# Float32 transformer block with two attention branches, MLP, embedding and pooling mixer

A Trainium2 kernel in Tile, and a series of changes to it. Each change is traced through the code, then its result is given.

The kernel's projections split their float32 operands into high and low F32R parts and multiply with three matmuls, high by high, high by low and low by high. Weight units are loaded in order by `w_dma`, split by `w_split` on the Scalar, Vector and GpSimd engines, and freed by `w_drop`; pages come from a pool of 44 slots, half pages from one of 12, and PSUM banks from one of 8. Attention is a list of 32 `Swa` and 32 `Fox` units whose stages `s0` to `s3` a step loop runs at the lags in `LAGS`, while `feed` mixes in projection work from `fillers`. Gates, attention outputs and other intermediates go to DRAM tiles and are loaded back for the later phases. `defer` and `tick` set where an instruction stands in the code order; the framework derives the semaphore waits from the reads and writes of each tile.

## The inputs

The reference program's inputs, by name, type and shape:

~~~text
x: float32 [1, 1024, 1024]
p: float32 [1, 1, 1024, 256]
g_mix: float32 [1, 1024]
w_in: float32 [1, 1024, 4360]
b_forget: float32 [1, 8]
swa_sinks: float32 [1, 8]
w_br_swa: float32 [1, 512, 1024]
w_br_fox: float32 [1, 512, 1024]
w_mix_out: float32 [1, 1024, 1024]
g_mlp: float32 [1, 1024]
w_ff1: float32 [1, 1024, 4096]
w_ff2: float32 [1, 4096, 1024]
g_ple: float32 [1, 1024]
w_ple_gate: float32 [1, 1024, 1024]
w_ple_proj: float32 [1, 256, 1024]
g_final: float32 [1024]
norm_w_2: float32 [1, 1024]
pool_in_w_2: float32 [1, 1024, 2048]
pool_group_w_2: float32 [1, 4, 256, 256]
pool_group_b_2: float32 [1, 4, 256]
pool_scale_2: float32 [1, 1024]
pool_out_w_2: float32 [1, 1024, 1024]
gla_in_w_2: float32 [0, 1024, 3088]
gla_gk_w_2: float32 [0, 16, 512]
gla_gk_b_2: float32 [0, 512]
gla_head_norm_w_2: float32 [0, 256]
gla_out_w_2: float32 [0, 1024, 1024]
final_norm_w_2: float32 [1024]
~~~

## The kernel

This version passes the check below. Parts that the changes do not touch are left out, as marked.

~~~python
from contextlib import ExitStack
from itertools import chain
import numpy as np
import concourse.bass as bass
import concourse.tile as tile
from concourse import mybir
from concourse._compat import with_exitstack
F32 = mybir.dt.float32
F32R = mybir.dt.float32r
ACTF = mybir.ActivationFunctionType
ALU = mybir.AluOpType
P = 128
S = 1024
D = 1024
KT = D // P
HD = 64
HEADS = 8
DFF = 4096
CH = 4
NCHUNK = DFF // (CH * P)
EPS = 1e-6
BIG = 3.0e38
PAGES = 44
NT2 = 12
IN_ORDER = [("s", 2), ("s", 3)]
# ... lines 26 to 29 left out
class Pending:
    def __init__(self):
        self.seqs = []
    def defer(self, *steps):
        self.seqs.append(list(steps))
    def tick(self):
        for seq in list(self.seqs):
            seq.pop(0)()
            if not seq:
                self.seqs.remove(seq)
    def flush(self):
        while self.seqs:
            self.tick()
@with_exitstack
def block_kernel(ctx: ExitStack, tc: tile.TileContext, a: dict):
    nc = tc.nc
    pg = ctx.enter_context(tc.tile_pool(name="pg", bufs=PAGES))
    t2p = ctx.enter_context(tc.tile_pool(name="t2p", bufs=NT2))
    cst = ctx.enter_context(tc.tile_pool(name="cst", bufs=1))
    sm = ctx.enter_context(tc.tile_pool(name="sm", bufs=8))
    dmp = ctx.enter_context(tc.tile_pool(name="dmp", bufs=2))
    psp = ctx.enter_context(tc.tile_pool(name="psp", bufs=8, space=bass.MemoryType.PSUM))
    drm = ctx.enter_context(tc.tile_pool(name="drm", bufs=1, space=bass.MemoryType.DRAM))
    ctx.enter_context(tc.manual_schedule())
    uid = [0]
    def nop():
        pass
    def nm(s):
        uid[0] += 1
        return f"{s}_{uid[0]}"
    def page(dt=F32, name="pg"):
        return pg.tile([P, 1024], dt, tag="pg", name=nm(name))
    def half(dt=F32, name="t2"):
        return t2p.tile([P, 512], dt, tag="t2", name=nm(name))
    def bank(name="ps"):
        return psp.tile([P, 512], F32, tag="ps", name=nm(name))
    def small(n, name="sm"):
        return sm.tile([P, n], F32, tag=f"sm{n}", name=nm(name))
    def f32(ap):
        return ap.bitcast(F32)
    V, A, G, T = nc.vector, nc.scalar, nc.gpsimd, nc.tensor
    pend = Pending()
    defer, tick = pend.defer, pend.tick
    def mm(out, lhsT, rhs, start, stop):
        T.matmul(out, lhsT=lhsT, rhs=rhs, start=start, stop=stop)
    def load(out, in_):
        nc.sync.dma_start(out=out, in_=in_)
    def store(out, in_):
        defer(nop, nop, nop, lambda: nc.sync.dma_start(out=out, in_=in_))
    def const(name, shape):
        t = cst.tile(shape, F32, name=name)
        load(t, a[name])
        return t
    units = []
    def add_units(name, n):
        first = len(units)
        for i in range(n):
            units.append(a[name][i])
        return list(range(first, first + n))
    U_first = add_units("w_first", 4)
    U_in = add_units("w_in", 30)
    U_plep = add_units("w_plep", 2)
    U_bra = add_units("w_bra", 4)
    U_brb = add_units("w_brb", 4)
    U_mix = add_units("w_mix", 8)
    U_ff1, U_ff2 = [], []
    for c in range(NCHUNK):
        for i in range(CH):
            U_ff1.append(len(units))
            units.append(a["w_ff1"][c * CH + i])
        for i in range(CH):
            U_ff2.append(len(units))
            units.append(a["w_ff2"][c * CH + i])
    U_pleg = add_units("w_pleg", 8)
    U_pin, U_grp = [], []
    for i in range(16):
        U_pin.append(len(units))
        units.append(a["w_pin"][i])
        if i in (3, 11):
            U_grp.append(len(units))
            units.append(a["w_grp"][len(U_grp) - 1])
    U_pout = add_units("w_pout", 8)
    raw, hi_t, lo_t = {}, {}, {}
    ptr = {"dma": 0, "split": 0}
    pool_share = {"n": 0}
    fast = U_first + U_ff2[:CH] + U_pin[:3] + U_grp
    def w_dma(i):
        while ptr["dma"] <= min(i, len(units) - 1):
            j = ptr["dma"]
            raw[j] = page(F32, "wr")
            load(raw[j], units[j])
            ptr["dma"] += 1
    def w_lo(j):
        pool_share["n"] += 1
        eng = V if pool_share["n"] % 3 == 0 or j in fast else G
        eng.tensor_tensor(out=lo_t[j], in0=raw.pop(j), in1=f32(hi_t[j]), op=ALU.subtract)
    def w_split(j, now=False):
        hi_t[j] = page(F32R, "wh")
        lo_t[j] = page(F32R, "wl")
        def s_hi():
            A.copy(out=hi_t[j], in_=raw[j])
        def s_lo():
            w_lo(j)
        if now:
            s_hi()
            s_lo()
        else:
            defer(s_hi, s_lo)
    def w_ahead(split_to, dma_to, now=False):
        w_dma(max(dma_to, split_to))
        while ptr["split"] <= min(split_to, len(units) - 1):
            w_split(ptr["split"], now)
            ptr["split"] += 1
    def w_need(i):
        w_ahead(i, i, now=True)
        while i in raw:
            tick()
        return hi_t[i], lo_t[i]
    def w_drop(i):
        del hi_t[i], lo_t[i]
    ones = cst.tile([P, P], F32, name="ones")
    G.memset(ones, 1.0)
    mhalf = cst.tile([P, 1], F32, name="mhalf")
    G.memset(mhalf, -0.5)
    A.activation(out=small(1, "warm"), in_=mhalf, func=ACTF.Square)
    gmix = const("g_mix", [P, KT])
    xT, uh, ul = {}, {}, {}
    def prep_x(k):
        uh[k], ul[k] = page(F32R, "uh"), page(F32R, "ul")
        for c in ([slice(0, 512), slice(512, 1024)] if k == 0 else [slice(0, 1024)]):
            A.activation(out=uh[k][:, c], in_=xT[k][:, c], func=ACTF.Identity, scale=gmix[:, k:k + 1])
            V.scalar_tensor_tensor(out=ul[k][:, c], in0=xT[k][:, c], scalar=gmix[:, k:k + 1], in1=f32(uh[k][:, c]),
                                   op0=ALU.mult, op1=ALU.subtract)
    def sq_x(k):
        A.activation(out=xT[k], in_=xT[k], func=ACTF.Square)
        if k:
            V.tensor_tensor(out=xT[0], in0=xT[0], in1=xT[k], op=ALU.add)
            del xT[k]
    raw[0], xT[0] = page(F32, "wr"), page(F32, "xT")
    ptr["dma"] = 1
    for t, src in ((xT[0], a["xT"][0]), (raw[0], units[0])):
        load(t[:, 0:512], src[:, 0:512])
    load(xT[0][:, 512:1024], a["xT"][0][:, 512:1024])
    load(raw[0][:, 512:1024], units[0][:, 512:1024])
    for k in range(1, KT):
        if k % 2 == 0:
            w_dma(k // 2)
        xT[k] = page(F32, "xT")
        load(xT[k], a["xT"][k])
    ident = const("ident", [P, P])
    tri = const("tri", [P, P])
    wf_raw = half(F32, "wfr")
    load(wf_raw[:, 0:64], a["w_f"])
    wf = page(F32R, "wf")
    wfv = wf.rearrange("p (k c) -> p k c", k=KT)
    def prep_forget():
        G.memset(f32(wf), 0.0)
        rv = wf_raw[:, 0:64].rearrange("p (k c) -> p k c", k=KT)
        A.copy(out=wfv[:, :, 0:8], in_=rv)
        V.tensor_tensor(out=wfv[:, :, 8:16], in0=rv, in1=f32(wfv[:, :, 0:8]), op=ALU.subtract)
    bfor = const("b_forget", [P, HEADS])
    sink = const("sinks", [P, HEADS])
    cmask = const("cmask", [P, P])
    poolb = const("pool_b", [P, KT])
    pools = const("pool_s", [P, KT])
    rcnt = const("rcnt", [P, 64])
    def rsqrt_mean(ss, r=None):
        n = ss.shape[1]
        t = small(n, "rt")
        V.tensor_scalar(out=t, in0=ss, scalar1=1.0 / D, scalar2=EPS, op0=ALU.mult, op1=ALU.add)
        r = small(n, "rr") if r is None else r
        G.tensor_tensor(out=r, in0=t, in1=mhalf.to_broadcast([P, n]), op=ALU.pow)
        return r
    grp_ps = [[bank("g0") for _ in range(2)] for _ in range(3)]
    def first_cols(k, m):
        c = slice((k % 2) * 512 + m * P, (k % 2) * 512 + (m + 1) * P)
        return hi_t[k // 2][:, c], lo_t[k // 2][:, c]
    r_b = page(F32, "r_b")
    r1 = cst.tile([P, KT], F32, name="r1")
    def root_x():
        ps = bank("ss")
        for t in range(KT):
            mm(ps[:, t:t + 1], xT[0][:, t * P:(t + 1) * P], ones[:, 0:1], True, True)
        rsqrt_mean(ps[:, 0:KT], r1)
        xT.clear()
    def spread(r, dst, hf):
        ps = bank("rb")
        for j in range(4):
            t = hf * 4 + j
            T.matmul(ps[:, j * P:(j + 1) * P], lhsT=r[:, t:t + 1].to_broadcast([P, P]), rhs=ident, start=True, stop=True)
        V.tensor_copy(out=dst[:, hf * 512:(hf + 1) * 512], in_=ps)
    hi_t[0], lo_t[0] = page(F32R, "wh"), page(F32R, "wl")
    ptr["split"] = 1
# ... lines 223 to 249 left out
    def act_pairs(h):
        return [(uh[k][:, h * 512:(h + 1) * 512], ul[k][:, h * 512:(h + 1) * 512]) for k in range(KT)]
    def ws_half(ps, wts, acts):
        n = len(wts)
        for k in range(n):
            (wh, wl), (xh, xl) = wts[k], acts[k]
            mm(ps, wh, xh, k == 0, False)
            mm(ps, wh, xl, False, False)
            mm(ps, wl, xh, False, k == n - 1)
            yield 0.65
# ... lines 260 to 270 left out
    def drive(gen):
        for _ in gen:
            tick()
    def w_cols(u, nk=KT, c=P):
        hv = hi_t[u].rearrange("p (k c) -> p k c", k=nk)
        lv = lo_t[u].rearrange("p (k c) -> p k c", k=nk)
        return lambda m: [(hv[:, k, m * P:(m + 1) * P], lv[:, k, m * P:(m + 1) * P]) for k in range(nk)]
    def as_rows(ps, acts, wts):
        n = len(acts)
        for k in range(n):
# ... lines 281 to 287 left out
            yield 1.3
    def split_page(src, n=1, name="sp"):
        h, l = page(F32R, name + "h"), page(F32R, name + "l")
        A.copy(out=h, in_=src)
        V.tensor_tensor(out=l, in0=src, in1=f32(h), op=ALU.subtract)
        return h, l
    HS = [slice(0, 64), slice(64, 128)]
# ... lines 295 to 298 left out
        def s_hi():
            for hd in range(2):
                A.copy(out=tiles[hd][HS[hd], c], in_=t[HS[hd]])
        def s_lo():
            for hd in range(2):
                V.tensor_tensor(out=tiles[hd][HS[1 - hd], c], in0=t[HS[hd]],
                                in1=f32(tiles[hd][HS[hd], c]), op=ALU.subtract)
        return s_hi, s_lo
    def evac_q(ps, hf, tiles):
        defer(*evac_qk(ps, hf, -(HD ** -0.5), tiles))
    def evac_k(ps, hf, X, Y):
        s_hi, s_lo = evac_qk(ps, hf, 1.0, X)
        c = slice(hf * 512, (hf + 1) * 512)
        def s_swap():
            for hd in range(2):
                for i in range(2):
                    nc.sync.dma_start(out=f32(Y[hd][HS[i], c]), in_=f32(X[hd][HS[1 - i], c]))
        defer(s_hi, s_lo, s_swap)
    def evac_v(ps, hf):
        t = half(F32, "vT")
        c = slice(hf * 512, (hf + 1) * 512)
        V.tensor_tensor(out=t, in0=ps, in1=r_b[:, c], op=ALU.mult)
        return t
# ... lines 322 to 327 left out
        def s_hi():
            A.copy(out=dst[:, :, 0:HD], in_=src)
        def s_lo():
            V.tensor_tensor(out=dst[:, :, HD:P], in0=src, in1=f32(dst[:, :, 0:HD]), op=ALU.subtract)
# ... lines 332 to 338 left out
    def ev_first():
        for h in range(2):
            evac_k(grp_ps[0][h], h, swa["X"], swa["Y"])
        yield 0.0
        swaQ[0] = [page(F32R, "qS") for _ in range(2)]
        for h in range(2):
            evac_q(grp_ps[2][h], h, swaQ[0])
            yield 0.0
        for h in range(2):
            vts.append(evac_v(grp_ps[1][h], h))
            yield 0.0
        grp_ps.clear()
    done = set()
    c_dram = drm.tile([HEADS, S], F32, name="c_dram")
    oa_dram = drm.tile([4, P, 1024], F32, name="oa_dram")
    ob_dram = drm.tile([4, P, 1024], F32, name="ob_dram")
    def rest(n):
        for _ in range(n):
            yield 0.0
    def gen_forget():
# ... lines 359 to 374 left out
        yield 0.9
        two = half(F32, "f2")
        V.tensor_copy(out=two[:, 0:P], in_=ps[:, 0:P])
        tv = two[:, 0:P].rearrange("p (t c) -> p t c", t=KT)
        w = half(F32, "fw")
        y, e, s, s2, q, L = (w[:, i * 64:(i + 1) * 64] for i in range(6))
        V.tensor_tensor(out=y.rearrange("p (t c) -> p t c", t=KT), in0=tv[:, :, 0:8], in1=tv[:, :, 8:16], op=ALU.add)
        V.tensor_tensor(out=y.rearrange("p (t c) -> p t c", t=KT), in0=y.rearrange("p (t c) -> p t c", t=KT),
                        in1=bfor.unsqueeze(1).to_broadcast([P, KT, HEADS]), op=ALU.add)
        V.tensor_scalar(out=e, in0=y, scalar1=-1.0, scalar2=None, op0=ALU.mult)
        yield 0.0
# ... lines 386 to 388 left out
        yield 0.0
        V.tensor_scalar(out=s, in0=e, scalar1=2.0, scalar2=None, op0=ALU.add)
        yield 0.0
        V.reciprocal(out=s, in_=s)
# ... lines 393 to 397 left out
        V.tensor_scalar(out=q, in0=s2, scalar1=2.0 / 19.0, scalar2=None, op0=ALU.mult)
        yield 0.0
        for i in range(8, 0, -1):
            V.scalar_tensor_tensor(out=q, in0=q, scalar=2.0 / (2 * i + 1), in1=s2, op0=ALU.add, op1=ALU.mult)
            yield 0.0
        V.scalar_tensor_tensor(out=q, in0=q, scalar=2.0, in1=s, op0=ALU.add, op1=ALU.mult)
        yield 0.0
        V.scalar_tensor_tensor(out=L, in0=y, scalar=0.0, in1=q, op0=ALU.min, op1=ALU.subtract)
        yield 0.0
        yield from rest(8)
        ps = bank("cs")
        T.matmul(ps[:, 0:64], lhsT=tri, rhs=L, start=True, stop=False)
        for t in range(KT - 1):
            n = KT - 1 - t
            T.matmul(ps[:, (t + 1) * 8:64].rearrange("p (n h) -> p n h", n=n), lhsT=ones,
                     rhs=L[:, t * 8:(t + 1) * 8].unsqueeze(1).to_broadcast([P, n, HEADS]), start=False, stop=t == KT - 2)
        cc = half(F32, "cc")[:, 0:64]
        V.tensor_copy(out=cc.rearrange("p (h t) -> p h t", h=HEADS), in_=ps[:, 0:64].rearrange("p (t h) -> p h t", h=HEADS))
        yield from rest(4)
        ps = bank("ct")
        T.transpose(ps[0:64, 0:P], cc, ident)
        ct = half(F32, "ct")
        V.tensor_copy(out=ct[0:64, 0:P], in_=ps[0:64, 0:P])
        nc.sync.dma_start(out=c_dram.rearrange("h (t s) -> (h t) s", t=KT), in_=ct[0:64, 0:P])
        yield 0.1
    def gen_proj(u, evac):
        i = None if u is None else U_in[IN_ORDER.index(u)]
        if i is not None:
            w_need(i)
            w_ahead(i, i + 2)
            wts = w_cols(i)(0)
        else:
            wts = [first_cols(k, 3) for k in range(KT)]
            w_ahead(U_in[0], U_in[0] + 1)
        for hf in range(2):
            ps = bank("pj")
            for n, c in enumerate(ws_half(ps, wts, act_pairs(hf))):
                if n == 4 and i is not None and (hf == 0 or i == U_in[-1]):
                    w_ahead(i + 1 + hf, i + 2 + hf)
                yield c
            evac(ps, hf)
        if i is not None:
            w_drop(i)
        else:
            for j in U_first:
                w_drop(j)
    pair = {}
    def gen_pair(p):
# ... lines 446 to 448 left out
        def ev_v(ps, hf):
            vt[hf] = evac_v(ps, hf)
        yield from gen_proj(("v", p), ev_v)
        d["Q"] = [page(F32R, "qF") for _ in range(2)]
        n = 0
        for c in gen_proj(("q", p), lambda ps, hf: evac_q(ps, hf, d["Q"])):
            yield c
            n += 1
            if n in (2, 4):
                v_turn(vt[n // 2 - 1], d["V"][n // 2 - 1])
                yield 0.45
        d["X"] = [page(F32R, "kX") for _ in range(2)]
        d["Y"] = [page(F32R, "kY") for _ in range(2)]
        yield from gen_proj(("k", p), lambda ps, hf: evac_k(ps, hf, d["X"], d["Y"]))
    def gen_q(t):
        swaQ[t] = [page(F32R, "qS") for _ in range(2)]
        yield from gen_proj(("s", t) if t > 1 else None, lambda ps, hf: evac_q(ps, hf, swaQ[t]))
    def gen_start():
        side = chain(ev_first(), gen_forget())
        for c in chain(gen_q(1), gen_q(2), gen_q(3), gen_gate(0), gen_gate(1)):
            yield c
            yield next(side, 0.0)
        yield from side
    gate_dram = drm.tile([16, P, S], F32, name="gate_dram")
    def gen_gate(n):
        t = page(F32, "gate")
        def ev(ps, hf):
            c = slice(hf * 512, (hf + 1) * 512)
            V.tensor_tensor(out=t[:, c], in0=ps, in1=r_b[:, c], op=ALU.mult)
            if hf:
                store(gate_dram[n], t)
        yield from gen_proj(("g", n), ev)
    pp_dram = drm.tile([KT, P, D], F32, name="pp_dram")
    pT = []
    def gen_pT(split):
        for k in range(2):
            if split:
                pT[k] = split_page(pT[k], name="pT")
            else:
                pT.append(page(F32, "pT"))
                load(pT[k], a["pT"][k])
            yield 0.0
    oas = {}
    oar = {}
    def fetch_oa(i):
        oar[i] = page(F32, "oar")
        load(oar[i], oa_dram[i])
    def split_oa(i):
        u, hf = divmod(i, 2)
        oas[hf, u] = split_page(oar.pop(i), name="oa")
    def gen_ple():
        acts = pT
        for i in U_plep:
            w_need(i)
        w_ahead(U_plep[-1], U_bra[1])
        wts = [(hi_t[i], lo_t[i]) for i in U_plep]
        for t in range(KT):
            c = slice(t * P, (t + 1) * P)
            if t < 4:
                fetch_oa(t)
            ps = [bank("pp") for _ in range(2)]
            yield from as_rows(ps, [(h_[:, c], l_[:, c]) for h_, l_ in acts], wts)
            o = page(F32, "pp")
            A.copy(out=o[:, 0:512], in_=ps[0])
            V.tensor_copy(out=o[:, 512:1024], in_=ps[1])
            store(pp_dram[t], o)
            if 2 <= t < 6:
                split_oa(t - 2)
            if t >= 2:
                w_ahead(min(U_bra[0] + (t - 2) // 2, U_bra[2]), min(U_bra[1] + (t - 2) // 2, U_bra[3]))
        for i in U_plep:
            w_drop(i)
    negT = [page(F32, "negT") for _ in range(2)]
    swab = half(F32, "swab")
    load(swab[:, 0:256], a["swa_tab"])
    for h in range(HEADS):
        G.tensor_scalar(out=negT[h // 4][:, (h % 4) * 256:(h % 4 + 1) * 256], in0=swab[:, 0:256],
                        scalar1=2.0 ** (-8.0 * (h + 1) / HEADS), scalar2=None, op0=ALU.mult)
    oa = {}
    class Swa:
        LAGS = (0, 1, 3, 6)
        def __init__(self, u, g, n):
            self.u, self.g, self.n = u, g, n
            self.need = "start" if u else None
            self.cost = [0.45, 0.0, 0.45, 0.45]
        def s0(self):
            u, g, n = self.u, self.g, self.n
            base = max(n - 1, 0) * P
            w = 256 if n else P
            ps = bank("s")
            self.S = half(F32, "S")
            self.nm, self.z = small(2, "nm"), small(4, "z")
            for i in range(2):
                q = swaQ[2 * u + i][g][:, n * P:(n + 1) * P]
                o = ps[:, i * 256:(i + 1) * 256]
                mm(o, q, swa["X"][g][:, base:base + 256], True, False)
                mm(o, q, swa["Y"][g][:, base:base + 256], False, True)
            yield 0.45
            for i in range(2):
                h = 4 * g + 2 * u + i
                V.tensor_tensor_reduce(
                    out=self.S[:, i * 256:i * 256 + w], in0=ps[:, i * 256:i * 256 + w],
                    in1=negT[h // 4][:, (h % 4) * 256 + 256 - w:(h % 4 + 1) * 256], scale=1.0,
                    scalar=nsink[:, h:h + 1], op0=ALU.add, op1=ALU.min, accum_out=self.nm[:, i:i + 1])
            h = 4 * g + 2 * u
            V.tensor_tensor(out=self.z[:, 2:4], in0=sink[:, h:h + 2], in1=self.nm, op=ALU.add)
            for i in range(2):
                A.activation(out=self.S[:, i * 256:i * 256 + w], in_=self.S[:, i * 256:i * 256 + w],
                             func=ACTF.Exp, bias=self.nm[:, i:i + 1], scale=-1.0, accum_out=self.z[:, i:i + 1])
            A.activation(out=self.z[:, 2:4], in_=self.z[:, 2:4], func=ACTF.Exp)
        def s1(self):
            w = 256 if self.n else P
            V.tensor_tensor(out=self.z[:, 0:2], in0=self.z[:, 0:2], in1=self.z[:, 2:4], op=ALU.add)
            V.reciprocal(out=self.z[:, 0:2], in_=self.z[:, 0:2])
            sv = self.S.rearrange("p (i s) -> p i s", i=2)[:, :, 0:w]
            G.tensor_tensor(out=sv, in0=sv, in1=self.z[:, 0:2].unsqueeze(2).to_broadcast([P, 2, w]), op=ALU.mult)
            yield 0.0
        def s2(self):
# ... lines 567 to 572 left out
            yield 0.45
            self.ph, self.pl = half(F32R, "ph"), half(F32R, "pl")
            c = slice(0, nk * 256)
            A.copy(out=self.ph[:, c], in_=ps[:, c])
            V.tensor_tensor(out=self.pl[:, c], in0=ps[:, c], in1=f32(self.ph[:, c]), op=ALU.subtract)
        def s3(self):
# ... lines 579 to 587 left out
            yield 0.45
            if (u, n // 4) not in oa:
                oa[u, n // 4] = page(F32, "oa")
            t = half(F32, "ot")
            A.copy(out=t[0:64, 0:256], in_=ps[64:128, 0:256])
            dst = oa[u, n // 4].rearrange("p (t s) -> p t s", t=2)[HS[g], :, (n % 4) * P:(n % 4 + 1) * P]
            V.tensor_tensor(out=dst, in0=ps[0:64, 0:256].rearrange("p (t s) -> p t s", t=2),
                            in1=t[0:64, 0:256].rearrange("p (t s) -> p t s", t=2), op=ALU.add)
            if (u, n, g) == (1, 6, 0):
                fetch_c(0, 0)
            if n % 4 == 3 and g == 1:
                o = oa.pop((u, n // 4))
                store(oa_dram[u * 2 + n // 4], o)
    ob, cb = {}, {}
    def fetch_c(p, hd):
        if (p, hd) not in cb:
            cb[p, hd] = page(F32, "cb")
            load(cb[p, hd], c_dram[2 * p + hd:2 * p + hd + 1].to_broadcast([P, S]))
    class Fox:
        LAGS = (0, 1, 2, 3)
        def __init__(self, p, hd, Gq):
            self.p, self.hd, self.G = p, hd, Gq
            self.need = ("k", p)
            self.L = [256 * Gq + P, 256 * Gq + 2 * P]
            w = sum(sum(self.chunks(n)) for n in self.L) * 0.43 / 512
            self.cost = [w, 0.0, 0.109 * (4 * Gq + 3), 0.43 * (Gq + 1)]
        @staticmethod
        def chunks(n):
            if n <= 512:
                return [max(n, 256)]
            return [n - 256, 256] if n < 768 else [512, n - 512]
        def s0(self):
            p, hd, Gq = self.p, self.hd, self.G
            fetch_c(p, hd)
            if Gq == 2 and p * 2 + hd < 7:
                fetch_c(*divmod(p * 2 + hd + 1, 2))
            B = cb[p, hd]
# ... lines 625 to 631 left out
            for i in range(2):
                n, L = 2 * Gq + i, self.L[i]
                D_ = dmp.tile([P, P], F32, tag="dm", name=nm("dm"))
                G.tensor_tensor(out=D_, in0=B[:, L - P:L], in1=cmask, op=ALU.add)
                St = self.S[i]
                q = d["Q"][hd][:, n * P:(n + 1) * P]
                last, c0 = None, 0
                for w in self.chunks(L):
                    ps = bank("s")
                    mm(ps[:, 0:w], q, d["X"][hd][:, c0:c0 + w], True, False)
                    mm(ps[:, 0:w], q, d["Y"][hd][:, c0:c0 + w], False, True)
                    yield 0.43 * w / 512
                    cuts = [(c0, min(c0 + w, L - P), B), (max(c0, L - P), min(c0 + w, L), None)]
# ... lines 645 to 655 left out
        def s1(self):
            V.reciprocal(out=self.z, in_=self.z)
            for i, L in enumerate(self.L):
                if self.G < 2:
                    V.tensor_scalar(out=self.S[i][:, 0:L], in0=self.S[i][:, 0:L], scalar1=self.z[:, i:i + 1],
                                    scalar2=None, op0=ALU.mult)
                else:
                    G.tensor_tensor(out=self.S[i][:, 0:L], in0=self.S[i][:, 0:L],
                                    in1=self.z[:, i:i + 1].to_broadcast([P, L]), op=ALU.mult)
            yield 0.0
        def s2(self):
            nk = 2 * self.G + 2
            self.ph, self.pl = [], []
            for j0 in range(0, nk, 4):
                self.ph.append(page(F32R, "ph"))
                self.pl.append(page(F32R, "pl"))
                for j in range(j0, min(j0 + 4, nk), 2):
                    ps = bank("t")
# ... lines 674 to 686 left out
        def s3(self):
# ... lines 688 to 690 left out
            for j in range(nk):
# ... lines 692 to 695 left out
                yield 0.215
            if p not in ob:
                ob[p] = page(F32, "ob")
            t = half(F32, "ot")
            A.copy(out=t[0:64, 0:256], in_=ps[64:128, 0:256])
            V.tensor_tensor(out=ob[p][HS[hd], Gq * 256:(Gq + 1) * 256], in0=ps[0:64, 0:256], in1=t[0:64, 0:256],
                            op=ALU.add)
            if hd == 1 and Gq == (0 if p == 3 else 3):
                src = ob.pop(p).rearrange("p (g i c) -> p g i c", i=2, c=P)
                dst = ob_dram[p].rearrange("p (g i c) -> p g i c", i=2, c=P)
                for i in range(2):
                    store(dst[:, :, i], src[:, :, 1 - i])
    attn_units = [Swa(u, g, n) for u in range(2) for n in range(KT) for g in range(2)]
    attn_units += [Fox(p, hd, Gq if (p, hd) != (3, 1) else 3 - Gq) for p in range(4) for hd in range(2) for Gq in range(4)]
    fillers = [("start", gen_start, 60.3)]
    for kind, n in IN_ORDER:
        if kind == "g" and n > 1:
            fillers.append((("g", n), lambda n=n: gen_gate(n), 10.4))
            if n in (12, 14):
                fillers.append((("pT", n), lambda n=n: gen_pT(n == 14), 0.0))
        elif kind == "k":
            fillers.append((("k", n), lambda n=n: gen_pair(n), 32.1))
    fillers.append(("ple", gen_ple, 20.8))
    fstate = {"cum": 0.0, "i": 0, "gen": None}
    def fill_step():
        if fstate["i"] >= len(fillers):
            return False
        if fstate["gen"] is None:
            fstate["gen"] = fillers[fstate["i"]][1]()
        try:
            fstate["cum"] += next(fstate["gen"])
            tick()
        except StopIteration:
            key = fillers[fstate["i"]][0]
            defer(nop, nop, nop, lambda: done.add(key))
            fstate["gen"] = None
            fstate["i"] += 1
        return True
    def fill_until(key):
        while key not in done:
            assert fill_step()
        pend.flush()
    LEAD, TAIL = 18.5, 12.0
    total_fill = sum(f[2] for f in fillers)
    total_attn = sum(sum(x.cost) for x in attn_units)
    def feed(x):
        while fstate["cum"] < LEAD + (total_fill - LEAD - TAIL) * x / total_attn:
            if not fill_step():
                break
    nsink = cst.tile([P, HEADS], F32, name="nsink")
    V.tensor_scalar(out=nsink, in0=sink, scalar1=-1.0, scalar2=None, op0=ALU.mult)
    feed(0.0)
    pend.flush()
    acum = 0.0
    N = len(attn_units)
    for step in range(N + 3):
        for st, lag in ((3, 6), (3, 3), (2, 3), (2, 2), (1, 1), (0, 0)):
            i = step - lag
            if not 0 <= i < N:
                continue
            x = attn_units[i]
            if lag != x.LAGS[st]:
                continue
            if st == 0 and x.need is not None and x.need not in done:
                fill_until(x.need)
            for c in getattr(x, f"s{st}")():
                acum += c
                tick()
                feed(acum)
                if step >= N - 1:
                    fill_step()
    while fstate["i"] < len(fillers):
        fill_step()
    uh.clear()
    ul.clear()
    def split_halves(src, dst, i):
        for hf in range(2):
            if (hf, i // 2) not in dst:
                dst[hf, i // 2] = (page(F32R, "bh"), page(F32R, "bl"))
            h_, l_ = (x[:, (i % 2) * 512:(i % 2 + 1) * 512] for x in dst[hf, i // 2])
            c = slice(hf * 512, (hf + 1) * 512)
            A.copy(out=h_, in_=src[:, c])
            V.tensor_tensor(out=l_, in0=src[:, c], in1=f32(h_), op=ALU.subtract)
    def inner_acts(d, hf):
        return [tuple(x[:, (i % 2) * 512:(i % 2 + 1) * 512] for x in d[hf, i // 2]) for i in range(4)]
    gt = {}
    def load_gate(n):
        if n < 16:
            gt[n] = page(F32, "gate")
            load(gt[n], gate_dram[n])
            A.activation(out=gt[n], in_=gt[n], func=ACTF.Sigmoid)
    obs, ya, mix = {}, {}, {}
    pend.flush()
    load_gate(0)
    for m in range(KT):
# ... lines 791 to 793 left out
        ps = [bank("ya") for _ in range(2)]
        w_ahead(min(i + 1 + m % 2, U_brb[-1]), i + 2)
        drive(ws_both(ps, w_cols(i, 4, 256)(m % 2), [inner_acts(oas, h) for h in range(2)]))
        for h in range(2):
            if (h, m // 2) not in ya:
                ya[h, m // 2] = page(F32, "ya")
            V.tensor_tensor(out=ya[h, m // 2][:, (m % 2) * 512:(m % 2 + 1) * 512], in0=ps[h],
# ... lines 801 to 810 left out
    def load_half(j):
        if j < 16:
            hf, m = divmod(j, KT)
            gh_[j] = half(F32, "gth")
            load(gh_[j], gate_dram[2 * m + 1][:, hf * 512:(hf + 1) * 512])
            A.activation(out=gh_[j], in_=gh_[j], func=ACTF.Sigmoid)
    load_half(0)
    load_half(1)
    for hf in range(2):
        for m in range(KT):
# ... lines 821 to 834 left out
            def links(m=m, hf=hf, g=g):
                h_, l_ = (x[:, (m % 2) * 512:(m % 2 + 1) * 512] for x in mix[hf, m // 2])
                y = ya[hf, m // 2][:, (m % 2) * 512:(m % 2 + 1) * 512]
                def s0():
                    V.tensor_tensor(out=g, in0=g, in1=y, op=ALU.add)
                    if m % 2:
                        del ya[hf, m // 2]
                def s1():
                    A.copy(out=h_, in_=g)
                def s2():
                    V.tensor_tensor(out=l_, in0=g, in1=f32(h_), op=ALU.subtract)
                return s0, s1, s2
            defer(*links())
            if hf == 1 and m % 2:
                w_drop(i)
        for k2 in range(2):
            del obs[hf, k2]
    def half_acts(d, t):
        out = []
        for k in range(KT):
            h_, l_ = d[t // 4, k // 2]
            c = slice((k % 2) * 512 + (t % 4) * P, (k % 2) * 512 + (t % 4 + 1) * P)
            out.append((h_[:, c], l_[:, c]))
        return out
    def mov_acts(d, hf):
        out = []
        for k in range(KT):
            h_, l_ = d[hf, k // 2]
            c = slice((k % 2) * 512, (k % 2 + 1) * 512)
            out.append((h_[:, c], l_[:, c]))
        return out
    def bcast_row(name):
        t = page(F32, name)
        load(t, a[name].to_broadcast([P, D]))
        return t
    def turn(u, t, dst, rows=False):
        hf = t // 4
        if rows:
            dst[t] = (page(F32R, "th"), page(F32R, "tl"))
        for kq in range(2):
            ps = bank("tr")
            for kk in range(4):
                T.transpose(ps[:, kk * P:(kk + 1) * P], u[kq][:, kk * P:(kk + 1) * P], ident)
            if rows:
                h_, l_ = (x[:, kq * 512:(kq + 1) * 512] for x in dst[t])
                A.copy(out=h_, in_=ps)
                V.tensor_tensor(out=l_, in0=ps, in1=f32(h_), op=ALU.subtract)
                continue
            for kp in range(2):
                key = (hf, kq * 2 + kp)
                if key not in dst:
                    dst[key] = (page(F32R, "th"), page(F32R, "tl"))
            pieces = []
            for kp in range(2):
                h_, l_ = (x.rearrange("p (k s) -> p k s", k=2)[:, :, (t % 4) * P:(t % 4 + 1) * P]
                          for x in dst[hf, kq * 2 + kp])
                src = ps[:, kp * 256:(kp + 1) * 256].rearrange("p (k s) -> p k s", k=2)
                A.copy(out=h_, in_=src)
                pieces.append((h_, l_, src))
            for h_, l_, src in pieces:
                V.tensor_tensor(out=l_, in0=src, in1=f32(h_), op=ALU.subtract)
    def row_acts(d, t):
        return [tuple(x[:, k * P:(k + 1) * P] for x in d[t]) for k in range(KT)]
    H = {}
    gml = bcast_row("g_mlp")
    def stat(src, ss):
        for q in range(2):
            j = half(F32, "sq")
            A.activation(out=j, in_=src[:, q * 512:(q + 1) * 512], func=ACTF.Square, accum_out=ss[:, q:q + 1])
    def add_halves(out, ss):
        v = ss.rearrange("p (t h) -> p t h", h=2)
        V.tensor_tensor(out=out.unsqueeze(2), in0=v[:, :, 0:1], in1=v[:, :, 1:2], op=ALU.add)
    def rsqrt_halves(ss, r):
        add_halves(r, ss)
        rsqrt_mean(r, r)
    class Turns:
        def __init__(self, dst, gain, rows=False):
            self.dst, self.gain, self.rows, self.next, self.u = dst, gain, rows, 0, None
        def make(self, upto):
            t = self.next
            if self.u is None and t < min(upto, KT):
                self.u = [half(F32, "u") for _ in range(2)]
                for q in range(2):
                    c = slice(q * 512, (q + 1) * 512)
                    V.tensor_tensor(out=self.u[q], in0=H[t][:, c], in1=self.gain[:, c], op=ALU.mult)
        def turn(self):
            if self.u is not None:
                turn(self.u, self.next, self.dst, self.rows)
                self.u = None
                self.next += 1
        def upto(self, t):
            while self.next < t:
                self.make(t)
                self.turn()
    def row_pairs(acts, wts):
        ps = [[bank("rp") for _ in range(2)] for _ in range(2)]
        def run():
            for k, (wh, wl) in enumerate(wts):
                for i in range(2):
# ... lines 934 to 957 left out
    ss2, r2 = cst.tile([P, 2 * KT], F32, name="ss2"), cst.tile([P, KT], F32, name="r2")
    def load_x(t):
        if t < KT:
            H[t] = page(F32, "h")
            load(H[t], a["x"][t])
# ... lines 963 to 989 left out
    def root2():
        add_halves(r2, ss2)
        V.tensor_scalar(out=r2, in0=r2, scalar1=1.0 / D, scalar2=EPS, op0=ALU.mult, op1=ALU.add)
        V.reciprocal(out=r2, in_=r2)
    u3 = {}
    ss3 = cst.tile([P, 2 * KT], F32, name="ss3")
    r3 = cst.tile([P, KT], F32, name="r3")
    def ev_ff(ps, fh, fl, c):
        r = half(F32, "re")
        A.activation(out=r, in_=ps, func=ACTF.Relu)
        f = half(F32, "ff")
        def s0():
            V.scalar_tensor_tensor(out=f, in0=ps, scalar=0.0, in1=r, op0=ALU.max, op1=ALU.mult)
        def s1():
            A.copy(out=fh[:, c], in_=f)
        def s2():
            V.tensor_tensor(out=fl[:, c], in0=f, in1=f32(fh[:, c]), op=ALU.subtract)
        defer(s0, s1, s2)
    for c in range(NCHUNK):
        F = [(page(F32R, "fh"), page(F32R, "fl")) for _ in range(CH)]
# ... lines 1010 to 1076 left out
        F = None
# ... lines 1078 to 1082 left out
    x2_dram = drm.tile([KT, P, D], F32, name="x2_dram")
    u4 = {}
    ssf, ss4 = (cst.tile([P, 2 * KT], F32, name=x) for x in ("ssf", "ss4"))
    rf, r4 = (cst.tile([P, KT], F32, name=x) for x in ("rf", "r4"))
# ... lines 1087 to 1091 left out
    def load_pp(t):
        if t < KT:
            pp[t] = page(F32, "ppr")
            load(pp[t], pp_dram[t])
    def embed(t, ps):
        sg = [half(F32, "sg") for _ in range(2)]
        for f in range(2):
            c = slice(f * 512, (f + 1) * 512)
            A.activation(out=sg[f], in_=ps[f], func=ACTF.Sigmoid, scale=r3[:, t:t + 1])
            V.tensor_tensor(out=sg[f], in0=sg[f], in1=pp[t][:, c], op=ALU.mult)
            V.tensor_tensor(out=H[t][:, c], in0=sg[f], in1=H[t][:, c], op=ALU.add)
        del pp[t]
    def after(t):
        st = {}
        def s0():
            stat(H[t], ssf[:, 2 * t:2 * t + 2])
        def s1():
            rsqrt_halves(ssf[:, 2 * t:2 * t + 2], rf[:, t:t + 1])
        def s2():
            st["x"] = page(F32, "x2")
            if t < KT - 1:
                G.tensor_tensor(out=st["x"], in0=H[t], in1=rf[:, t:t + 1].to_broadcast([P, D]), op=ALU.mult)
                G.tensor_tensor(out=st["x"], in0=st["x"], in1=gf, op=ALU.mult)
            else:
                V.scalar_tensor_tensor(out=st["x"], in0=H[t], scalar=rf[:, t:t + 1], in1=gf, op0=ALU.mult, op1=ALU.mult)
        def s3():
            nc.sync.dma_start(out=x2_dram[t], in_=st["x"])
            stat(st["x"], ss4[:, 2 * t:2 * t + 2])
            st.clear()
        def s4():
            rsqrt_halves(ss4[:, 2 * t:2 * t + 2], r4[:, t:t + 1])
        def s5():
            G.tensor_tensor(out=r4[:, t:t + 1], in0=r4[:, t:t + 1], in1=rf[:, t:t + 1], op=ALU.mult)
# ... lines 1125 to 1159 left out
    Y = {}
    def pooled(ps, g):
        U = page(F32, "U")
# ... lines 1163 to 1168 left out
        def dbl():
            s, w = st["s"], st["w"]
            n = page(F32, "win")
            V.tensor_tensor(out=n[:, w:S], in0=s[:, w:S], in1=s[:, 0:S - w], op=ALU.add)
            V.tensor_copy(out=n[:, 0:w], in_=s[:, 0:w])
            st["s"], st["w"] = n, 2 * w
        def mean():
            s = st["s"]
            o = page(F32, "po")
            V.scalar_tensor_tensor(out=o, in0=s, scalar=1.0 / win, in1=U, op0=ALU.mult, op1=ALU.subtract)
            V.tensor_tensor(out=s[:, 0:win], in0=s[:, 0:win], in1=rcnt[:, g * 16:g * 16 + win], op=ALU.mult)
            V.tensor_tensor(out=o[:, 0:win], in0=s[:, 0:win], in1=U[:, 0:win], op=ALU.subtract)
            st["o"] = o
        def s_hi():
            A.copy(out=h_, in_=st["o"])
        def s_lo():
            V.tensor_tensor(out=l_, in0=st["o"], in1=f32(h_), op=ALU.subtract)
            st.clear()
        defer(*([dbl] * (g + 1)), mean, s_hi, s_lo)
        return h_, l_
    def silu_gate(ps, m):
        o = page(F32, "sl")
        for h in range(2):
            c = slice(h * 512, (h + 1) * 512)
            s = half(F32, "sgm")
            V.tensor_tensor(out=o[:, c], in0=ps[h], in1=r_b4[:, c], op=ALU.mult)
            A.activation(out=s, in_=o[:, c], func=ACTF.Sigmoid)
            V.scalar_tensor_tensor(out=o[:, c], in0=o[:, c], scalar=pools[:, m:m + 1], in1=s,
                                   op0=ALU.mult, op1=ALU.mult)
        return o
# ... lines 1199 to 1257 left out
                def s1(m=m, c=c, y=y):
                    A.copy(out=Y[m][0][:, c], in_=y)
                def s2(m=m, c=c, y=y):
                    V.tensor_tensor(out=Y[m][1][:, c], in0=y, in1=f32(Y[m][0][:, c]), op=ALU.subtract)
# ... lines 1262 to 1268 left out
    def load_x2(t):
        if t < KT:
            H[t] = page(F32, "x2r")
            load(H[t], x2_dram[t])
    rl, ssl = cst.tile([P, KT], F32, name="rl"), cst.tile([P, 2 * KT], F32, name="ssl")
    fw = bcast_row("final_norm_w_2")
    def add_res(t, f, ps):
        c = slice(f * 512, (f + 1) * 512)
        V.tensor_tensor(out=H[t][:, c], in0=ps, in1=H[t][:, c], op=ALU.add)
    def finish(t):
        def s1():
            rsqrt_halves(ssl[:, 2 * t:2 * t + 2], rl[:, t:t + 1])
        def s2():
            V.scalar_tensor_tensor(out=H[t], in0=H[t], scalar=rl[:, t:t + 1], in1=fw, op0=ALU.mult, op1=ALU.mult)
            nc.sync.dma_start(out=a["out"][t], in_=H.pop(t))
        return lambda: stat(H[t], ssl[:, 2 * t:2 * t + 2]), s1, s2
    def y_acts(t):
        return [(Y[m][0][:, t * P:(t + 1) * P], Y[m][1][:, t * P:(t + 1) * P]) for m in range(KT)]
# ... lines 1287 to 1322 left out
def _tiles(w, nk):
    c = 1024 // nk
    K, N = w.shape
    return np.ascontiguousarray(w.reshape(nk, P, N // c, c).transpose(2, 1, 0, 3)).reshape(N // c, P, 1024)
# ... lines 1327 to 1382 left out
_NAMES = ["x", "p", "g_mix", "w_in", "b_forget", "swa_sinks", "w_br_swa", "w_br_fox", "w_mix_out", "g_mlp",
          "w_ff1", "w_ff2", "g_ple", "w_ple_gate", "w_ple_proj", "g_final", "norm_w_2", "pool_in_w_2",
          "pool_group_w_2", "pool_group_b_2", "pool_scale_2", "pool_out_w_2", "final_norm_w_2"]
def kernel(**inputs):
# ... lines 1387 to 1392 left out
    for name, v in laid.items():
        v = np.ascontiguousarray(v)
        arrays[f"in_{name}_dram"] = v
        aps[name] = nc.dram_tensor(f"in_{name}_dram", v.shape, F32, kind="ExternalInput").ap()
    aps["out"] = nc.dram_tensor("out_0_dram", (KT, P, D), F32, kind="ExternalOutput").ap()
# ... lines 1398 to 1402 left out
~~~

## The check

Each version is built for the chip and then run in the instruction-level simulator with its race detector on. The run must end, and the outputs must be finite and agree with the reference within bounds. A version can fail by a data race (a PSUM bank conflict among them), a semaphore race, a deadlock, NaN or inf, wrong values, a read of memory that it has not written, or a refusal by the build. The simulator fills memory that was never written with NaN and refuses most reads of bytes that still belong to an earlier tile. Tile gives a tile its slot at its first write; tiles of one tag take their slots in the order in which the code first writes them, while other ready work may be reordered; a deadlock over slots is found when the kernel is built.

## Change 1, to the kernel above

~~~diff
--- before.py
+++ after.py
@@ -511,7 +511,7 @@
             o = page(F32, "pp")
             A.copy(out=o[:, 0:512], in_=ps[0])
             V.tensor_copy(out=o[:, 512:1024], in_=ps[1])
-            store(pp_dram[t], o)
+            nc.sync.dma_start(out=pp_dram[t], in_=o)
             if 2 <= t < 6:
                 split_oa(t - 2)
             if t >= 2:
@@ -526,7 +526,7 @@
                         scalar1=2.0 ** (-8.0 * (h + 1) / HEADS), scalar2=None, op0=ALU.mult)
     oa = {}
     class Swa:
-        LAGS = (0, 1, 3, 6)
+        LAGS = (0, 1, 3, 5)
         def __init__(self, u, g, n):
             self.u, self.g, self.n = u, g, n
             self.need = "start" if u else None
~~~

The change issues the `pp_dram` store in `gen_ple` at once instead of deferring it, and sets the last entry of `Swa.LAGS` to 5. Two things are to be checked: whether the step loop's tuple holds a pair that runs `Swa.s3` at its listed lag, so that `oa_dram` is written, and whether the DMA to `pp_dram[t]` reads `o` only after both copies have filled it.

`Swa.LAGS` now ends in 5, and the step loop's tuple offers stage 3 only at lags 6 and 3. For each of the 32 `Swa` units `if lag != x.LAGS[st]:` skips both, while `s0`, `s1` and `s2` still match `(0, 0)`, `(1, 1)` and `(2, 3)`. `s3` is the stage that fills `oa[u, n // 4]` and, when `n % 4 == 3 and g == 1`, calls `store(oa_dram[u * 2 + n // 4], o)`. Those four calls, one for each block of `oa_dram`, are never reached.

In `gen_ple`, `A.copy` writes columns 0 to 511 of `o` and `V.tensor_copy` writes columns 512 to 1023. Both stand before the DMA in the code, so the framework makes the DMA wait for both engines. Deferring only moved the place of issue, and this place holds.

The same function calls `fetch_oa(t)` for `t` from 0 to 3. Its `load(oar[i], oa_dram[i])` reads a whole block that nothing has stored, and `split_oa` would carry the NaN into `oas`, which feeds the `ya` matmuls.

Verdict: it produces NaN or inf.

Result: the version produced NaN or inf.

~~~text
NonfiniteError: oa_dram_385 has 131072 nan elements, 100%
~~~

## Change 2, to the kernel above

~~~diff
--- before.py
+++ after.py
@@ -465,7 +465,7 @@
         yield from gen_proj(("s", t) if t > 1 else None, lambda ps, hf: evac_q(ps, hf, swaQ[t]))
     def gen_start():
         side = chain(ev_first(), gen_forget())
-        for c in chain(gen_q(1), gen_q(2), gen_q(3), gen_gate(0), gen_gate(1)):
+        for c in chain(gen_q(1), gen_q(2), gen_q(3), gen_gate(0)):
             yield c
             yield next(side, 0.0)
         yield from side
@@ -476,7 +476,7 @@
             c = slice(hf * 512, (hf + 1) * 512)
             V.tensor_tensor(out=t[:, c], in0=ps, in1=r_b[:, c], op=ALU.mult)
             if hf:
-                store(gate_dram[n], t)
+                nc.sync.dma_start(out=gate_dram[n], in_=t)
         yield from gen_proj(("g", n), ev)
     pp_dram = drm.tile([KT, P, D], F32, name="pp_dram")
     pT = []
~~~

The change takes `gen_gate(1)` out of the chain in `gen_start` and issues the `gate_dram` store in `gen_gate` at once instead of deferring it. Two things are to be checked: whether some entry of `fillers` still runs `gen_gate(1)`, so that `gate_dram[1]` is written before `load_half` reads it, and whether the DMA in `ev` reads `t` only after both halves are written.

The loop that builds `fillers` appends a gate entry only under `if kind == "g" and n > 1:`. Gates 2 to 15 get entries, and gates 0 and 1 depend on the chain in `gen_start`. That chain now ends in `gen_gate(0)`. Gate 1 stands in neither place, so `gen_gate(1)` is never started. Each `gen_gate(n)` writes only `gate_dram[n]`, so block 1 of that DRAM tile is never stored.

In `ev`, the Vector engine writes `t[:, 0:512]` on the first call and `t[:, 512:1024]` on the second. The DMA is under `if hf:`, so it is issued only on the second call, behind both writes, and the framework makes it wait for them. This place holds for every gate that runs.

The gap is met in the mix phase. `load_half(0)` has `hf` and `m` equal to 0, so it loads `gate_dram[2 * m + 1][:, hf * 512:(hf + 1) * 512]`, which is the first half of block 1. All 128 by 512 elements were never written and hold NaN, and the Sigmoid that follows would carry it on.

Verdict: it produces NaN or inf.

Result: the version produced NaN or inf.

~~~text
NonfiniteError: gate_dram_387 has 65536 nan elements, 100%
~~~

## Change 3, to the kernel above

~~~diff
--- before.py
+++ after.py
@@ -13,6 +13,7 @@
 S = 1024
 D = 1024
 KT = D // P
+NH = S // 512
 HD = 64
 HEADS = 8
 DFF = 4096
@@ -112,7 +113,7 @@
     raw, hi_t, lo_t = {}, {}, {}
     ptr = {"dma": 0, "split": 0}
     pool_share = {"n": 0}
-    fast = U_first + U_ff2[:CH] + U_pin[:3] + U_grp
+    fast = U_first + U_ff2[:CH] + U_pin[:3]
     def w_dma(i):
         while ptr["dma"] <= min(i, len(units) - 1):
             j = ptr["dma"]
@@ -147,8 +148,6 @@
         return hi_t[i], lo_t[i]
     def w_drop(i):
         del hi_t[i], lo_t[i]
-    ones = cst.tile([P, P], F32, name="ones")
-    G.memset(ones, 1.0)
     mhalf = cst.tile([P, 1], F32, name="mhalf")
     G.memset(mhalf, -0.5)
     A.activation(out=small(1, "warm"), in_=mhalf, func=ACTF.Square)
@@ -178,6 +177,8 @@
         load(xT[k], a["xT"][k])
     ident = const("ident", [P, P])
     tri = const("tri", [P, P])
+    ones = cst.tile([P, P], F32, name="ones")
+    G.memset(ones, 1.0)
     wf_raw = half(F32, "wfr")
     load(wf_raw[:, 0:64], a["w_f"])
     wf = page(F32R, "wf")
@@ -526,7 +527,7 @@
                         scalar1=2.0 ** (-8.0 * (h + 1) / HEADS), scalar2=None, op0=ALU.mult)
     oa = {}
     class Swa:
-        LAGS = (0, 1, 3, 6)
+        LAGS = (0, 1, 3, 5)
         def __init__(self, u, g, n):
             self.u, self.g, self.n = u, g, n
             self.need = "start" if u else None
@@ -749,7 +750,7 @@
     acum = 0.0
     N = len(attn_units)
     for step in range(N + 3):
-        for st, lag in ((3, 6), (3, 3), (2, 3), (2, 2), (1, 1), (0, 0)):
+        for st, lag in ((3, 5), (3, 3), (2, 3), (2, 2), (1, 1), (0, 0)):
             i = step - lag
             if not 0 <= i < N:
                 continue
~~~

The change adds `NH`, drops `U_grp` from `fast`, creates and fills `ones` later, and moves `Swa.s3` from lag 6 to lag 5 in both `LAGS` and the step loop. Two things are to be checked: whether every unit's stages each match one pair of the step loop and run in order, and whether `ones` is filled before any matmul that reads it is issued.

`Swa.LAGS` is now `(0, 1, 3, 5)` and the tuple begins with `(3, 5)`. A `Swa` unit matches `(0, 0)`, `(1, 1)`, `(2, 3)` and `(3, 5)`, and skips `(3, 3)` and `(2, 2)`. A `Fox` unit, with `(0, 1, 2, 3)`, matches `(0, 0)`, `(1, 1)`, `(2, 2)` and `(3, 3)`, and skips the other two. Each unit thus runs four stages once, at rising steps. `Swa.s2` fills `ph` and `pl` at step i + 3 and `s3` follows at i + 5, so these half pages are held one step less than at lag 6. The last `Swa` unit, 31, stores at step 36, and unit 63 ends at step 66, the last of `range(N + 3)`.

`ones` is filled after `tri`, still above the definitions of `root_x` and `gen_forget`, whose matmuls read it. `prep_x` and `sq_x`, defined between the two places, do not touch it, and the framework makes each reader wait for the memset.

Without `U_grp` in `fast`, `w_lo` may pick GpSimd for those units. The operands are SBUF pages, which GpSimd already subtracts for other units.

Verdict: it passes the check.

Result: the version passed the check.

## Change 4, to the kernel above

~~~diff
--- before.py
+++ after.py
@@ -404,15 +404,21 @@
         yield 0.0
         V.scalar_tensor_tensor(out=L, in0=y, scalar=0.0, in1=q, op0=ALU.min, op1=ALU.subtract)
         yield 0.0
-        yield from rest(8)
+        yield from rest(3)
         ps = bank("cs")
-        T.matmul(ps[:, 0:64], lhsT=tri, rhs=L, start=True, stop=False)
-        for t in range(KT - 1):
-            n = KT - 1 - t
-            T.matmul(ps[:, (t + 1) * 8:64].rearrange("p (n h) -> p n h", n=n), lhsT=ones,
-                     rhs=L[:, t * 8:(t + 1) * 8].unsqueeze(1).to_broadcast([P, n, HEADS]), start=False, stop=t == KT - 2)
-        cc = half(F32, "cc")[:, 0:64]
-        V.tensor_copy(out=cc.rearrange("p (h t) -> p h t", h=HEADS), in_=ps[:, 0:64].rearrange("p (t h) -> p h t", h=HEADS))
+        T.matmul(ps[:, 0:64], lhsT=tri, rhs=L, start=True, stop=True)
+        T.matmul(ps[:, 64:128], lhsT=ones, rhs=L, start=True, stop=True)
+        tot = half(F32, "tot")
+        V.tensor_copy(out=tot[:, 0:128], in_=ps[:, 0:128])
+        run = tot[:, 128:192]
+        V.memset(run[:, 0:8], 0.0)
+        for t in range(1, KT):
+            V.tensor_tensor(out=run[:, t * 8:(t + 1) * 8], in0=run[:, (t - 1) * 8:t * 8],
+                            in1=tot[:, 64 + (t - 1) * 8:64 + t * 8], op=ALU.add)
+        cc = tot[:, 192:256]
+        V.tensor_tensor(out=cc.rearrange("p (h t) -> p h t", h=HEADS),
+                        in0=tot[:, 0:64].rearrange("p (t h) -> p h t", h=HEADS),
+                        in1=run.rearrange("p (t h) -> p h t", h=HEADS), op=ALU.add)
         yield from rest(4)
         ps = bank("ct")
         T.transpose(ps[0:64, 0:P], cc, ident)
@@ -432,8 +438,8 @@
         for hf in range(2):
             ps = bank("pj")
             for n, c in enumerate(ws_half(ps, wts, act_pairs(hf))):
-                if n == 4 and i is not None and (hf == 0 or i == U_in[-1]):
-                    w_ahead(i + 1 + hf, i + 2 + hf)
+                if hf == 0 and n == 4 and i is not None:
+                    w_ahead(i + 1, i + 2)
                 yield c
             evac(ps, hf)
         if i is not None:
~~~

The change rebuilds the forget-gate cumulative sum from two matmuls and Vector additions, shortens a rest, and drops the second-half `w_ahead` call for the last `U_in` unit. Two things are to be checked: whether `cc` holds the full running sum when both matmuls into the `cs` bank set `start=True`, and whether `gen_ple` still finds both `U_plep` units split, with slots for them.

The first matmul puts each block's inner running sum in columns 0 to 63, and the second puts the block totals in columns 64 to 127 of the same bank. The Trainium skill's page "PSUM — Partial Sum Buffer" says that such a start clears only written-bits and leaves data outside the output. Neither result is accumulated onto afterwards, so both reach `tot`. `run` begins with zeros, and block t adds the total of block t - 1, so it holds totals 0 to t - 1. `cc` adds that to the inner sum. The column ranges of `tot` are disjoint, and each Vector add waits for the one it reads. `tot` takes the one half page that `cc` took.

For the last `U_in` unit, `w_ahead(i, i + 2)` has already loaded both `U_plep` units, and the call at `n == 4` splits the first. In `gen_ple`, `w_need` calls `w_ahead(i, i, now=True)`, which splits the second on the spot. Its high and low pages are first written after `w_drop(i)` has given up the two pages of the last `U_in` unit.

Verdict: it passes the check.

Result: the version passed the check.

## Change 5, to the kernel above

~~~diff
--- before.py
+++ after.py
@@ -178,6 +178,8 @@
         load(xT[k], a["xT"][k])
     ident = const("ident", [P, P])
     tri = const("tri", [P, P])
+    ones = cst.tile([P, P], F32, name="ones")
+    G.memset(ones, 1.0)
     wf_raw = half(F32, "wfr")
     load(wf_raw[:, 0:64], a["w_f"])
     wf = page(F32R, "wf")
@@ -749,7 +751,7 @@
     acum = 0.0
     N = len(attn_units)
     for step in range(N + 3):
-        for st, lag in ((3, 6), (3, 3), (2, 3), (2, 2), (1, 1), (0, 0)):
+        for st, lag in ((3, 5), (3, 3), (2, 3), (2, 2), (1, 1), (0, 0)):
             i = step - lag
             if not 0 <= i < N:
                 continue
~~~

The change creates and fills a second `ones` tile after `tri`, keeping the first, and replaces the pair `(3, 6)` by `(3, 5)` in the step loop. Two things are to be checked: whether a pair of the step loop equals the `s3` entry of `Swa.LAGS`, so that `oa_dram` is written, and whether the second `ones` can take its place in `cst` beside the first.

`Swa.LAGS` still reads `(0, 1, 3, 6)`, and the tuple's stage 3 pairs are now `(3, 5)` and `(3, 3)`. For a `Swa` unit the test `if lag != x.LAGS[st]:` compares 5 and 3 with 6 and skips both. Its `s0`, `s1` and `s2` match, but `s3` runs for none of the 32 units. `s3` is where `oa[u, n // 4]` is filled and where `store(oa_dram[u * 2 + n // 4], o)` is called, so the four blocks of `oa_dram` stay unwritten. `Fox` units still match `(3, 3)`.

The two `ones` tiles share a name, and so one slot of `cst` with `bufs=1`. The first tile's only access is its memset. `root_x` and `gen_forget` are defined below the second and find it when they look up `ones`. The slot is therefore free after the first memset, and this place holds.

`gen_ple` calls `fetch_oa(t)` for `t` from 0 to 3, and `load(oar[i], oa_dram[i])` reads blocks in which every element is still the NaN of unwritten memory.

Verdict: it produces NaN or inf.

Result: the version produced NaN or inf.

~~~text
NonfiniteError: oa_dram_387 has 131072 nan elements, 100%
~~~

## Change 6, on top of change 4

~~~diff
--- before.py
+++ after.py
@@ -13,6 +13,7 @@
 S = 1024
 D = 1024
 KT = D // P
+NH = S // 512
 HD = 64
 HEADS = 8
 DFF = 4096
@@ -74,8 +75,6 @@
         T.matmul(out, lhsT=lhsT, rhs=rhs, start=start, stop=stop)
     def load(out, in_):
         nc.sync.dma_start(out=out, in_=in_)
-    def store(out, in_):
-        defer(nop, nop, nop, lambda: nc.sync.dma_start(out=out, in_=in_))
     def const(name, shape):
         t = cst.tile(shape, F32, name=name)
         load(t, a[name])
@@ -112,7 +111,6 @@
     raw, hi_t, lo_t = {}, {}, {}
     ptr = {"dma": 0, "split": 0}
     pool_share = {"n": 0}
-    fast = U_first + U_ff2[:CH] + U_pin[:3] + U_grp
     def w_dma(i):
         while ptr["dma"] <= min(i, len(units) - 1):
             j = ptr["dma"]
@@ -121,7 +119,7 @@
             ptr["dma"] += 1
     def w_lo(j):
         pool_share["n"] += 1
-        eng = V if pool_share["n"] % 3 == 0 or j in fast else G
+        eng = V if j < 4 or pool_share["n"] % 3 == 0 or U_pin[0] <= j <= U_pin[2] else G
         eng.tensor_tensor(out=lo_t[j], in0=raw.pop(j), in1=f32(hi_t[j]), op=ALU.subtract)
     def w_split(j, now=False):
         hi_t[j] = page(F32R, "wh")
@@ -147,8 +145,6 @@
         return hi_t[i], lo_t[i]
     def w_drop(i):
         del hi_t[i], lo_t[i]
-    ones = cst.tile([P, P], F32, name="ones")
-    G.memset(ones, 1.0)
     mhalf = cst.tile([P, 1], F32, name="mhalf")
     G.memset(mhalf, -0.5)
     A.activation(out=small(1, "warm"), in_=mhalf, func=ACTF.Square)
@@ -178,6 +174,8 @@
         load(xT[k], a["xT"][k])
     ident = const("ident", [P, P])
     tri = const("tri", [P, P])
+    ones = cst.tile([P, P], F32, name="ones")
+    G.memset(ones, 1.0)
     wf_raw = half(F32, "wfr")
     load(wf_raw[:, 0:64], a["w_f"])
     wf = page(F32R, "wf")
@@ -471,7 +469,7 @@
         yield from gen_proj(("s", t) if t > 1 else None, lambda ps, hf: evac_q(ps, hf, swaQ[t]))
     def gen_start():
         side = chain(ev_first(), gen_forget())
-        for c in chain(gen_q(1), gen_q(2), gen_q(3), gen_gate(0), gen_gate(1)):
+        for c in chain(gen_q(1), gen_q(2), gen_q(3), gen_gate(0)):
             yield c
             yield next(side, 0.0)
         yield from side
@@ -482,7 +480,7 @@
             c = slice(hf * 512, (hf + 1) * 512)
             V.tensor_tensor(out=t[:, c], in0=ps, in1=r_b[:, c], op=ALU.mult)
             if hf:
-                store(gate_dram[n], t)
+                nc.sync.dma_start(out=gate_dram[n], in_=t)
         yield from gen_proj(("g", n), ev)
     pp_dram = drm.tile([KT, P, D], F32, name="pp_dram")
     pT = []
@@ -517,7 +515,7 @@
             o = page(F32, "pp")
             A.copy(out=o[:, 0:512], in_=ps[0])
             V.tensor_copy(out=o[:, 512:1024], in_=ps[1])
-            store(pp_dram[t], o)
+            nc.sync.dma_start(out=pp_dram[t], in_=o)
             if 2 <= t < 6:
                 split_oa(t - 2)
             if t >= 2:
@@ -532,7 +530,7 @@
                         scalar1=2.0 ** (-8.0 * (h + 1) / HEADS), scalar2=None, op0=ALU.mult)
     oa = {}
     class Swa:
-        LAGS = (0, 1, 3, 6)
+        LAGS = (0, 1, 3, 5)
         def __init__(self, u, g, n):
             self.u, self.g, self.n = u, g, n
             self.need = "start" if u else None
@@ -603,7 +601,7 @@
                 fetch_c(0, 0)
             if n % 4 == 3 and g == 1:
                 o = oa.pop((u, n // 4))
-                store(oa_dram[u * 2 + n // 4], o)
+                defer(nop, lambda: nc.sync.dma_start(out=oa_dram[u * 2 + n // 4], in_=o))
     ob, cb = {}, {}
     def fetch_c(p, hd):
         if (p, hd) not in cb:
@@ -709,13 +707,15 @@
             if hd == 1 and Gq == (0 if p == 3 else 3):
                 src = ob.pop(p).rearrange("p (g i c) -> p g i c", i=2, c=P)
                 dst = ob_dram[p].rearrange("p (g i c) -> p g i c", i=2, c=P)
-                for i in range(2):
-                    store(dst[:, :, i], src[:, :, 1 - i])
+                def spill():
+                    for i in range(2):
+                        nc.sync.dma_start(out=dst[:, :, i], in_=src[:, :, 1 - i])
+                defer(nop, spill)
     attn_units = [Swa(u, g, n) for u in range(2) for n in range(KT) for g in range(2)]
     attn_units += [Fox(p, hd, Gq if (p, hd) != (3, 1) else 3 - Gq) for p in range(4) for hd in range(2) for Gq in range(4)]
-    fillers = [("start", gen_start, 60.3)]
+    fillers = [("start", gen_start, 49.9)]
     for kind, n in IN_ORDER:
-        if kind == "g" and n > 1:
+        if kind == "g" and n:
             fillers.append((("g", n), lambda n=n: gen_gate(n), 10.4))
             if n in (12, 14):
                 fillers.append((("pT", n), lambda n=n: gen_pT(n == 14), 0.0))
@@ -755,7 +755,7 @@
     acum = 0.0
     N = len(attn_units)
     for step in range(N + 3):
-        for st, lag in ((3, 6), (3, 3), (2, 3), (2, 2), (1, 1), (0, 0)):
+        for st, lag in ((3, 5), (3, 3), (2, 3), (2, 2), (1, 1), (0, 0)):
             i = step - lag
             if not 0 <= i < N:
                 continue
@@ -890,14 +890,9 @@
                 key = (hf, kq * 2 + kp)
                 if key not in dst:
                     dst[key] = (page(F32R, "th"), page(F32R, "tl"))
-            pieces = []
-            for kp in range(2):
-                h_, l_ = (x.rearrange("p (k s) -> p k s", k=2)[:, :, (t % 4) * P:(t % 4 + 1) * P]
-                          for x in dst[hf, kq * 2 + kp])
+                h_, l_ = (x.rearrange("p (k s) -> p k s", k=2)[:, :, (t % 4) * P:(t % 4 + 1) * P] for x in dst[key])
                 src = ps[:, kp * 256:(kp + 1) * 256].rearrange("p (k s) -> p k s", k=2)
                 A.copy(out=h_, in_=src)
-                pieces.append((h_, l_, src))
-            for h_, l_, src in pieces:
                 V.tensor_tensor(out=l_, in0=src, in1=f32(h_), op=ALU.subtract)
     def row_acts(d, t):
         return [tuple(x[:, k * P:(k + 1) * P] for x in d[t]) for k in range(KT)]
~~~

The change replaces `store` by direct or briefly deferred DMAs, makes gate 1 a filler, runs `Swa.s3` at lag 5, and alters `w_lo`'s engine choice, `ones` and `turn`. Two things are to be checked: whether `gen_gate(1)` runs exactly once with `U_in` taken in order, and whether each `oa_dram` and `ob_dram` DMA is issued after its page's writes and before its loads.

The `fillers` loop walks `IN_ORDER` under `if kind == "g" and n:`, so gate 1 gets one entry, at its own place. Gate 0 stays in `gen_start`, whose chain no longer names gate 1. `gen_proj` takes `U_in[IN_ORDER.index(u)]`, and `w_need(i)` splits every unit up to `i`. The list is drained before `load_half(0)` reads `gate_dram[1]`.

`Swa.s3` matches `(3, 5)`, two steps after `s2`. The unit with `n % 4 == 3` and `g == 1` is the eighth and last writer of its page, and the DMA is issued two ticks later, the fourth within step 36. `feed` lets `gen_ple`, the last filler, call `fetch_oa` only past 97 percent of `total_attn`, and the extra `fill_step` calls begin at step 63. `spill` follows the last add into `ob[p]`, and `pend.flush()` before `load_gate(0)` issues any remainder ahead of the mix phase.

The gate and `pp_dram` DMAs stand behind both half writes. `w_lo` only picks another engine, `ones` is filled above `root_x`, and `turn` splits the same slices, one pair at a time.

Verdict: it passes the check.

Result: the version passed the check.
